# A change to a kernel

A Trainium2 kernel in raw Bass. Each change is traced through the code before it is run; then its result is given, and at the end why.

## The inputs

From the reference program:

~~~python
D_MODEL = 1024
BATCH = 1
SEQ = 512
DEPTH = 1
HEAD_DIM = 64
BRANCH_W = D_MODEL // 4
N_BRANCH = 4
N_HEADS = BRANCH_W // HEAD_DIM
SC_K = 3
SB_BLOCK = 128
SSM_GROUPS = 2
SSM_STATE = 64
SSM_CONV_K = 4
SSM_CHUNK = 256
SSM_CONV_DIM = BRANCH_W + 2 * SSM_GROUPS * SSM_STATE
MOBA_BLOCK = 256
MOBA_TOPK = 3
MOBA_QCHUNK = 128
SEQ_MULTIPLE = 256
FFN_HIDDEN = ((8 * D_MODEL + 3 * 256 - 1) // (3 * 256)) * 256
RMS_EPS = 1e-6
W_A_IN = 3 * BRANCH_W
W_B_IN = 3 * BRANCH_W
W_C_IN = BRANCH_W + SSM_CONV_DIM + N_HEADS
W_D_IN = 3 * BRANCH_W
W_G_IN = N_BRANCH * D_MODEL
IN_SPLITS = [W_A_IN, W_A_IN + W_B_IN, W_A_IN + W_B_IN + W_C_IN,
             W_A_IN + W_B_IN + W_C_IN + W_D_IN]
N_IN = W_A_IN + W_B_IN + W_C_IN + W_D_IN + W_G_IN
CHUNK = 64
EPS = 1e-6
ATT_HEADS = 16
ATT_KV_HEADS = 2
ATT_GROUP = ATT_HEADS // ATT_KV_HEADS
ATT_WIDTH = ATT_HEADS * HEAD_DIM
KV_WIDTH = ATT_KV_HEADS * HEAD_DIM
WINDOW = 128
WINDOW_CHUNKS = WINDOW // CHUNK
ROPE_THETA = 500000.0
def setup_inputs(seed=0):
    out = dict(first_inputs(seed))
    for name, value in second_inputs(seed + 1).items():
        if name != "x":
            out[name + "_2"] = value
    return out
def setup_inputs(seed=0):
    import zlib
    import numpy as np
    out = dict(_drawn_inputs(seed))
    spreads = {}
    factors = {'ssm_conv_b': 4.486,
     'ssm_norm_g': 6.155,
     'norm2_g': 4.616,
     'final_g': 2.75,
     'norm_g_2': 3.039,
     'b_merge_2': 24.563,
     'att_sinks_2': 64.0,
     'sg_b_2': 2.889,
     'sg_ln_g_2': 8.0,
     'sg_ln_b_2': 28.96}
    for name, (base, spread) in spreads.items():
        noise = np.random.default_rng([zlib.crc32(name.encode()), seed]).standard_normal(out[name].shape)
        drawn = base * np.exp(spread * noise) if base else spread * noise
        out[name] = __import__('jax').numpy.asarray(drawn.astype(out[name].dtype))
    for name, factor in factors.items():
        out[name] = (out[name] * factor).astype(out[name].dtype)
    return out
~~~

## The kernel

This version passes the check below. Parts that the changes do not touch are left out, as marked.

~~~python
import numpy as np
import concourse.bass as bass
from concourse import mybir
from contextlib import ExitStack
from dataclasses import dataclass
SEQ, DM = 512, 1024
P = 128
KD = DM // P
TT = SEQ // P
HEADS, DH = 4, 64
BW = HEADS * DH
FFN = 2816
# ... lines 13 to 16 left out
UC = 256
# ... lines 18 to 30 left out
for _n, _w in (("g1", 8), ("ca", 6), ("cw", 16), ("cb", 4), ("ng", 2), ("dsk", 2), ("g2", 8), ("fg", 8),
# ... lines 32 to 35 left out
NPAR = _at
# ... lines 37 to 55 left out
def build_program(nc, xt, par, cst1, cst2a, w_in, w_branch, w_o, w_gu, w_down, w_in2, sg_w, sg_b, ln_g,
# ... lines 57 to 62 left out
    with ctx:
# ... lines 64 to 67 left out
        def sem(name):
            if name not in sems:
                sems[name] = ctx.enter_context(nc.semaphore(name))
            return sems[name]
        raw = place("raw", [P, 2, 8, UC], 0)
        whi = place("whi", [P, 2, 8, UC], 16, f32r)
        wlo = place("wlo", [P, 2, 8, UC], 32, f32r)
# ... lines 75 to 77 left out
        xT = place("xT", [P, KD, SEQ], 60)
        hh = place("hh", [P, KD, SEQ], 76, f32r)
        hl = place("hl", [P, KD, SEQ], 92, f32r)
        c1 = place("c1", [P, 640], 108)
        ones_r = place("ones_r", [P, P], 110.5, f32r)
        prm = place("prm", [P, NPAR], 112)
# ... lines 84 to 176 left out
        y2h, y2l = hh, hl
# ... lines 178 to 213 left out
        ones = c1[:, 256:384]
        neg_strict = c1[:, 384:512]
        negmask = c1[:, 512:640]
        warm = place("warm", [P, P], U0)[:, :]
        def pcol(name, i, n=1):
            return prm[:, PAR[name][0] + i:PAR[name][0] + i + n]
# ... lines 220 to 233 left out
        mrl = sml[:, 144:148]
        wnm = sml[:, 148:156]
        wls = sml[:, 156:164]
        wsum = sml[:, 72:88]
        wmx = sml[:, 8:72].rearrange("p (m h e i) -> p m h e i", m=8, h=2, e=2)
        ln_sum = sml[:, 172:176]
        ln_neg = sml[:, 176:180]
        ln_sq = sml[:, 180:184]
        lrs = sml[:, 228:232]
        row_sq = sml[:, 172:180].rearrange("p (t h) -> p t h", h=2)
        row_b = sml[:, 180:184]
        row_sq2 = sml[:, 184:186]
        half_c = sml[:, 232:252]
        G = [ctx.enter_context(nc.psum_tensor(f"gemm{i}", [P, 512], f32)) for i in range(4)]
        mix01 = ctx.enter_context(nc.psum_tensor("mix01", [P, 1024], f32))
        M = [mix01[:, 0:512], mix01[:, 512:1024]] + [ctx.enter_context(nc.psum_tensor(f"mix{i}", [P, 512], f32)) for i in (2, 3)]
# ... lines 250 to 256 stand in the diff
        w_score = mix01[:, :].rearrange("p (h e c) -> p h e c", h=2, e=2)
        def w_min(v):
            return wnm[:, 4 * (v % 2):4 * (v % 2) + 4].rearrange("p (h e) -> p h e", h=2)
        def w_sums(v):
            return wsum[:, 8 * (v % 2):8 * (v % 2) + 8].rearrange("p (h e i) -> p h e i", h=2, e=2)
        def w_total(v):
            return wls[:, 4 * (v % 2):4 * (v % 2) + 4].rearrange("p (h e) -> p h e", h=2)
        def w_from(s):
            return P if s % TT == 0 else 0
        def za_tile(m):
            return za[:, m % 4, :] if m < 6 else za_last[:, m - 6, :]
        def as_f32(ap):
            return ap.bitcast(f32)
        def outer(row):
            return row.rearrange("p (c q) -> p c q", q=P)[:, 0::3, :]
        def halves(bank, row):
# ... lines 273 to 286 left out
        N_A, N_VV = 12, 8
        ORDER = (0, 2, 3, 1)
        N_B = 16
        n_b0, n_c0 = N_A, N_A + N_B
# ... lines 291 to 307 left out
        def tiles_before(n):
            return 2 * n + 2 * min(max(n - n_b0, 0), N_B)
# ... lines 310 to 333 left out
        def raw_block(u, f, k):
            return raw[:, u.n % 2, k * u.kt:(k + 1) * u.kt, f * P:(f + 1) * P]
# ... lines 336 to 379 left out
        BLOCK = {L_P1: whole(blk_v[0]), L_P5: [a[:, :, :] for a in blk_a], L_P2: whole(wide(raw, R3)), L_P3: whole(wide(raw, R2)),
                 L_P7: whole(blk_v[1]), L_P6: whole(blk_q), L_P4: whole(blk_w[R3])}
        LOW = {L_P1: whole(blk_v_lo[0]), L_P5: [a[:, :, :] for a in blk_a_lo], L_P2: whole(blk_r_lo[R3]), L_P3: whole(blk_r_lo[R2]),
               L_P7: whole(blk_v_lo[1]), L_P6: whole(blk_q_lo), L_P4: whole(wide(wlo, R3))}
        HIGH = {L_P1: x_hi[0], L_P5: wide(whi, R2), L_P2: wide(wlo, R2), L_P3: wide(whi, R3), L_P7: x_hi[1], L_P6: q_hi, L_P4: x_hi[0]}
# ... lines 385 to 389 left out
        N_SEVEN = len(SEVEN)
        C_END = SEVEN[-1].c0 + sums_of(SEVEN[-1].kind)
        p1_s, p5_s = (lambda t: blk_v[0][:, t, :]), (lambda t: blk_v[0][:, 2 + t, :])
        def kept(m):
            return slice(0, HALF if m < 4 else SEQ)
        K_GROUPS = (slice(0, 2), slice(2, 4))
        def later(ks):
            return slice(4 + ks.start, 4 + ks.stop)
        def raw_count(n):
            def dmas(m):
                return 2 if N_VV <= m < N_VV + 2 or n_b0 <= m < n_c0 or n_d0 <= m <= n_e0 else 1
            return 16 * sum(dmas(m) for m in range(n % 2, n + 1, 2))
        block = ctx.enter_context(nc.Block())
        @block.sync
        def _(sp):
            def load_x(i):
                sp.dma_start(xT[:, X_PIECES[i], :], xt[:, X_PIECES[i], :]).then_inc(sem(f"x_in{i}"), 16)
# ... lines 407 to 417 stand in the diff
                first_weights(q)
                load_x(q + 1)
            for n, c in enumerate(a_cols):
                if n >= 1:
                    slot_free(n)
                    if c is None:
                        for i, cv in enumerate((IN_VD, IN_VB)):
                            load(n, cols(w_in, cv, UC, 4 * (n - N_VV), 4), raw[:, n % 2, i::2, :])
                    else:
                        load(n, cols(w_in, c, UC))
                if n == 7:
                    sp.wait_ge(sem("ya"), 2)
                    sp.wait_ge(sem("silu"), 4)
                    for half, whole in ((bmx, bm), (cmx, cm)):
                        for to in (0, 64):
                            sp.dma_start(half[to:to + 64, :], whole[64 - to:P - to, :]).then_inc(sem("bc_swapped"), 16)
                    sp.wait_ge(sem("x_turned"), 1)
# ... lines 435 to 440 left out
                if n == 1:
                    sp.dma_start(c1[:, :], cst1).then_inc(sem("c1_in"), 16)
                    sp.dma_start(wdt_in[:, :, :], cols(w_in, IN_DT, HEADS)).then_inc(sem("wdt_in"), 16)
            def stream(n0, count, sources):
                with sp.Fori(0, count // 2) as i:
                    for j in range(2):
# ... lines 447 to 450 left out
                        sp.wait_ge(sem("lo_done"), 2 * u + 2 * (n0 - 1))
                        for src, dst in parts:
                            sp.dma_start(dst, src).then_inc(sem(f"raw_in{slot}"), 16)
            def tiles_of(w, c0, k0=0, k=KD, dst=raw, at=0):
# ... lines 455 to 461 left out
            for q, br in enumerate(ORDER[:2]):
                for u in range(4):
                    n = n_b0 + 4 * q + u
# ... lines 465 to 467 left out
                    if n == n_b0 + 1:
# ... lines 469 to 471 left out
                    if n == n_b0 + 5:
# ... lines 473 to 475 left out
            for q, br in enumerate(ORDER[2:], 2):
                stream(n_b0 + 4 * q, 4, both(tiles_of(w_in, IN_G + br * DM), tiles_of(w_branch[br], 0, 0, 2, raw_b)))
            stream(n_c0, 4, both(tiles_of(w_o, 0)))
            sp.wait_ge(sem("tile_done"), tiles_before(n_c0))
            for f, (n0, part, h0) in enumerate(ffn_units):
                half = part // 2
                stream(n0, part, lambda u, slot: [(cols(w_gu, (u + h0) * P + c, P), raw[:, slot, :, at:at + P])
                                                  for c, at in ((0, 0), (FFN, P))])
                def down_from(c0):
                    return both(tiles_of(w_down, c0, h0, half), tiles_of(w_down, c0, h0 + half, part - half, raw, half))
# ... lines 486 to 506 left out
            for k in (0, 4):
                load(n_e0, cols(w_in2, I2_K, UC, k, 4), raw[:, n_e0 % 2, k:k + 4])
            sp.wait_ge(sem("tile_done"), tiles_before(n_e0))
            sp.dma_start(wT[:, :, :], sg_w).then_inc(sem("wT_in"), 16)
            def stream_pairs(n0, first, second):
                with sp.Fori(0, 4) as p:
                    for j, (w, c0) in enumerate((first, second)):
# ... lines 514 to 516 left out
                        sp.wait_ge(sem("lo_done"), 4 * p + 2 * (n0 + j - 1))
                        sp.dma_start(raw[:, slot], src).then_inc(sem(f"raw_in{slot}"), 16)
# ... lines 519 to 545 left out
            def load_wide(u):
                slot = raw[:, (n_vs + u) % 2].rearrange("p (k a) c -> p k (a c)", a=2)
# ... lines 548 to 568 left out
            stream(n_gs + 6, 2, both(tiles_of(w_so, 2 * UC)))
            for i in range(2):
                slot_free(n_o2 + i)
                load(n_o2 + i, o2_block(4, 0) if i else o2_sums[SUM_4], wide(raw, (n_o2 + i) % 2))
            sp.wait_ge(sem("tile_done"), T_END)
            sp.wait_ge(sem("wT_in"), 208)
            sp.dma_start(blk_q[:, :, :], o2_sums[SUM_2]).then_inc(sem("wT_in"), 16)
            sp.dma_start(blk_w[R3][:, :, :], o2_block(4, 1)).then_inc(sem("wT_in"), 16)
            sp.wait_ge(sem("x_stored"), 128 + 64 * KD)
            for t in (2, 0, 1, 3):
                sp.dma_start(xr[t][:, :], x2_rows[t * P:(t + 1) * P, :]).then_inc(sem("rows_in"), 16)
            sp.wait_ge(sem("y2_sum"), KD)
            sp.dma_start(fg2b[:, :], fg2_row.partition_broadcast(P)).then_inc(sem("c2_in"), 16)
            for t, h, done, count in ((2, 0, "out_dve", 1), (2, 1, "out_act", 1), (3, 0, "out_dve", 2), (3, 1, "out_act", 2),
                                      (0, 0, "row_pre", 13), (0, 1, "out_dve", 3), (1, 1, "out_dve", 4)):
                sp.wait_ge(sem(done), count)
                sp.dma_start(out[t * P:(t + 1) * P, h * 512:(h + 1) * 512], xr[t][:, h * 512:(h + 1) * 512]).then_inc(sem("o_out"), 16)
# ... lines 586 to 592 stand in the diff
                    nc.gpsimd.tensor_tensor(a(wlo_b), a(raw_b), as_f32(a(whi_b)), ALU.subtract)
                for j in range(2):
# ... lines 595 to 601 stand in the diff
                        for s in range(2):
# ... lines 603 to 614 stand in the diff
            def plain_rest(u, b, f, k):
                return nc.gpsimd.tensor_tensor(part_of(wlo, u, b), raw_block(u, f, k), as_f32(part_of(whi, u, b)), sub)
            def first_rests(u):
                pool.wait_ge(sem("s_hi"), 5 * u.w + 1)
                plain_rest(u, A11, 0, 0)
                plain_rest(u, A12, 0, 1).then_inc(sem("lo_done"), 1)
            def fourth_rest(u):
                pool.wait_ge(sem("hi_done"), u.n + 1)
                pool.wait_ge(sem("s_made"), 3 * u.w + 3)
                plain_rest(u, A22, 1, 1).then_inc(sem("lo_done"), 1)
            def third_sum(u):
                pool.wait_ge(sem(f"raw_in{u.n % 2}"), raw_count(u.n))
                if u.w:
                    pool.wait_ge(sem("s3_lo"), u.w)
                nc.gpsimd.tensor_tensor(third_of(u), raw_block(u, 0, 0), raw_block(u, 1, 0), sub).then_inc(sem("s3_made"), 1)
            def third_rest(u):
                pool.wait_ge(sem("s_hi"), 5 * u.w + 4)
                nc.gpsimd.tensor_tensor(part_of(wlo, u, S3), third_of(u), as_f32(part_of(whi, u, S3)), sub)\
# ... lines 633 to 636 left out
            def seven_group(units, after):
# ... lines 638 to 644 left out
                for u, nx in zip(units, units[1:] + [None]):
# ... lines 646 to 655 left out
                    else:
                        rest(u.n + 1, (u.n + 1) % 2)
                after(units[-1])
            for f, (n0, part, h0) in enumerate(ffn_units):
                seven_group(HIDDEN[f], hidden)
                rests(n0 + part + 1, HIDDEN[f + 1][0].n if f < len(FFN_PARTS) - 1 else n_e0)
            def no_product(u):
                return
            rests(n_e0, n_ga)
            pool.wait_ge(sem("t_made"), 5)
            seven_group(SECOND, no_product)
            def block_rest(i):
                pool.wait_ge(sem("s_hi"), HIGH_AT[i])
                for k in range(4):
                    h, c = k // 2, k % 2
                    last = nc.gpsimd.tensor_tensor(LOW[i][h][:, c, :], BLOCK[i][h][:, c, :], as_f32(HIGH[i][:, k, :]), sub)
                last.then_inc(sem("s3_lo"), 1)
            rests(n_gs + 5, n_gs + 6)
            block_rest(L_P1)
            rests(n_gs + 6, N_UNITS)
# ... lines 676 to 722 left out
        def _(pe):
            mm = nc.tensor.matmul
            def gemm_fm(T, n, s, xh, xl, kts, col, first, whi_=whi, wlo_=wlo, hooks=None, ready=None):
# ... lines 726 to 729 left out
                if first:
                    pe.wait_ge(sem("hi_done"), n + 1)
# ... lines 732 to 739 left out
                if whi_ is whi:
                    pe.wait_ge(sem("lo_done"), 2 * n + 1 + col // P)
# ... lines 742 to 746 left out
            def wide_unit(n, half, T0, hook):
                s = n % 2
                for t in range(TT):
# ... lines 750 to 752 left out
                    if t == 0:
                        pe.wait_ge(sem("hi_done"), n + 1)
                    for i in range(4):
                        w = whi[:, s, 2 * i:2 * i + 2, :].rearrange("p a c -> p (a c)")
                        mm(o, hh[:, 4 * half + i, tok], w, start=(half == 0 and i == 0), stop=False)
                        mm(o, hl[:, 4 * half + i, tok], w, start=False, stop=False)
                    if t == 0:
                        pe.wait_ge(sem("lo_done"), 2 * n + 2)
                    for i in range(4):
                        w = wlo[:, s, 2 * i:2 * i + 2, :].rearrange("p a c -> p (a c)")
                        last = mm(o, hh[:, 4 * half + i, tok], w, start=False, stop=(half == 1 and i == 3))
                    if half == 1:
                        last.then_inc(sem("tile_done"), 1)
                    elif t == TT - 1:
                        last.then_inc(sem("half_done"), 1)
                    hook(t)
            def unit_fm(n, xh=hh, xl=hl, kts=KD, after=None, hooks=None, ready=None):
# ... lines 770 to 774 left out
            def unit_last_k(n, xh, xl, kts, ready, between=None, between_at=0, hooks=None):
                last_k, s = kts - 1, n % 2
                tiles = [(bank_of(tiles_before(n) + j), j * P) for j in range(2)]
                for j, (bank, col) in enumerate(tiles):
                    pe.wait_ge(sem("tile_free"), free_before(tiles_before(n) + j))
                    if j == 0:
                        pe.wait_ge(sem("hi_done"), n + 1)
                    for k in range(last_k):
                        if j == 0:
                            pe.wait_ge(sem(ready[0]), ready[1] + k + 1)
                        w = whi[:, s, k, col:col + P]
# ... lines 786 to 789 left out
                    pe.wait_ge(sem("lo_done"), 2 * n + 1 + j)
                    for k in range(last_k):
                        mm(bank[:, :], wlo[:, s, k, col:col + P], xh[:, k, :], start=False, stop=False)
                    if between and j == between_at:
                        between()
                pe.wait_ge(sem(ready[0]), ready[1] + kts)
                for bank, col in tiles:
                    w = whi[:, s, last_k, col:col + P]
                    mm(bank[:, :], w, xh[:, last_k, :], start=False, stop=False)
                    mm(bank[:, :], w, xl[:, last_k, :], start=False, stop=False)
                    mm(bank[:, :], wlo[:, s, last_k, col:col + P], xh[:, last_k, :], start=False, stop=True).then_inc(sem("tile_done"), 1)
            def first_unit():
                pe.wait_ge(sem("warm"), 1)
                for i in range(WARM):
                    mm(G[0][:, 0:P], warm, warm, start=True, stop=True)
                def products(w, x, k, start=False, stop=False):
                    for j in range(2):
                        last = mm(G[j][:, :], w[:, 0, k, j * P:(j + 1) * P], x[:, k, :], start=start, stop=stop)
# ... lines 808 to 827 stand in the diff
                pe.wait_ge(sem("sq_sum"), KD)
                mm(M[0][:, :], ones_r[:, :], x_sqh[:, :], start=True, stop=False)
                mm(M[0][:, :], ones_r[:, :], x_sql[:, :], start=False, stop=True).then_inc(sem("r_ps"), 1)
            def st_dt():
                pe.wait_ge(sem("wdt"), 1)
                for k in range(KD):
                    o = M[0][32 * (k % 4):32 * (k % 4) + 32, :]
                    last = mm(o, wdt[:, k, :], xT[:, k, :], start=(k < 4), stop=(k >= 4), tile_position=(0, 32 * (k % 4)))
                last.then_inc(sem("dt_ps"), 1)
            def st_dtT():
                pe.wait_ge(sem("dt_f"), 1)
                for t in range(TT):
                    last = nc.tensor.transpose(M[0][:, t * P:(t + 1) * P], dtf[:, t * P:(t + 1) * P], ident)
                last.then_inc(sem("dt_ps"), 1)
            def st_acs():
                pe.wait_ge(sem("adt"), 1)
                mm(M[3][:, 0:TT * HEADS], u_incl, adt, start=True, stop=False)
                pe.wait_ge(sem("adt"), 2)
                mm(M[3][:, HEADS:TT * HEADS], ones, adt_past, start=False, stop=True).then_inc(sem("acs_ps"), 1)
# ... lines 847 to 875 left out
            def st_mn(g):
                if g:
                    pe.wait_ge(sem("yrstd"), g)
                else:
                    pe.wait_ge(sem("warm"), 2)
                pe.wait_ge(sem("ysq_lo"), g + 1)
                mm(M[1][:, :], ones_r[:, :], msqh[:, g, :], start=True, stop=False)
                mm(M[1][:, :], ones_r[:, :], msql[:, g, :], start=False, stop=True).then_inc(sem("ysum_ps"), 1)
# ... lines 884 to 949 left out
            for n in range(N_A):
# ... lines 951 to 954 left out
                elif n == 0:
                    first_unit()
                elif n == 1:
                    gemm_fm(2, 1, 1, hh, hl, KD, 0, True)
                    gemm_fm(3, 1, 1, hh, hl, KD, P, False, hooks={4: sum_squares})
                else:
                    unit_fm(n, after=after)
            for i in range(N_B):
                n = n_b0 + i
                s = n % 2
                yhi, ylo = ((yh[0], yl[0]), (yh[1], yl[1]), (ydh, ydl), (yh[0], yl[0]))[i // 4]
                for j in range(2):
                    T = tiles_before(n) + 2 * j
                    gemm_fm(T, n, s, hh, hl, KD, j * P, j == 0)
# ... lines 969 to 975 left out
            def seven_products(u, x, ready):
# ... lines 977 to 979 left out
                def product(o, b, xi, lo_ready=None):
                    if b in ready:
                        pe.wait_ge(sem(ready[b][0]), ready[b][1])
                    for k in range(u.kt):
                        wk = part_of(whi, u, b)[:, k, :]
                        mm(o, wk, x(xi, k)[0], start=(k == 0), stop=False)
                        mm(o, wk, x(xi, k)[1], start=False, stop=False)
                    if lo_ready:
                        pe.wait_ge(sem("lo_done"), lo_ready)
                    for k in range(u.kt):
                        last = mm(o, part_of(wlo, u, b)[:, k, :], x(xi, k)[0], start=False, stop=(k == u.kt - 1))
# ... lines 991 to 1006 left out
                pe.wait_ge(sem("hi_done"), n + 1)
# ... lines 1008 to 1017 left out
            def normed(xi, k):
                if xi < 3:
                    kt, tok = ((k, slice(0, HALF)), (k + 4, slice(0, HALF)), (k + 4, slice(HALF, SEQ)))[xi]
                    return hh[:, kt, tok], hl[:, kt, tok]
                return t_hi[:, xi - 3, k, :], t_lo[xi - 3][:, k, :]
            for f, (n0, part, h0) in enumerate(ffn_units):
                if f == 0:
                    def sum_rows():
                        pe.wait_ge(sem("warm"), 2)
                        pe.wait_ge(sem("acc0_lo"), 2)
                        mm(M[0][:, :], ones_r[:, :], acc0h[:, :], start=True, stop=False)
                        mm(M[0][:, :], ones_r[:, :], acc0l[:, :], start=False, stop=True).then_inc(sem("norm_ps"), 1)
                    unit_last_k(n0, hh, hl, KD, ("h_lo", KD), sum_rows)
# ... lines 1031 to 1037 left out
            def sum_both():
                pe.wait_ge(sem("acc0_lo"), 6)
                for i in range(2):
                    mm(M[i][:, :], ones_r[:, :], acc12h[i][:, :], start=True, stop=False)
                    last = mm(M[i][:, :], ones_r[:, :], acc12l[i][:, :], start=False, stop=True)
                last.then_inc(sem("norm_ps"), 1)
            unit_last_k(n_e0, hh, hl, KD, ("h_lo", 2 * KD))
# ... lines 1045 to 1105 left out
            for p in range(4):
                n = n_qz + 2 * p
                for u in range(2):
                    for j in range(2):
                        gemm_fm(tiles_before(n + u) + j, n + u, (n + u) % 2, hh, hl, KD, j * P, j == 0,
# ... lines 1111 to 1119 left out
            def normed_2(xi, k):
                if xi < 3:
                    kt, tok = ((k, slice(0, HALF)), (k + 4, slice(0, HALF)), (k + 4, slice(HALF, SEQ)))[xi]
                    return hh[:, kt, tok], hl[:, kt, tok]
                if xi == 6:
                    return hh[:, k, HALF:], hl[:, k, HALF:]
# ... lines 1126 to 1173 left out
            last_product(L_P1, B1, hh[:, 0:4, left], hl[:, 0:4, left])
# ... lines 1175 to 1178 left out
            last_product(L_P2, B3, hh[:, 4:8, left], hl[:, 4:8, left])
            last_product(L_P3, B4, hh[:, 4:8, right], hl[:, 4:8, right])
# ... lines 1181 to 1185 left out
            last_product(L_P4, B3, hh[:, 0:4, right], hl[:, 0:4, right], tiles=1)
            pe.wait_ge(sem("c_sum"), C_END + 4)
            last_tile(L_P4, (B3[1], B4[1]), hh[:, 0:4, right], hl[:, 0:4, right])
        @block.scalar
        def _(act):
            fn = nc.scalar.activation
            def split(n, i=0):
# ... lines 1193 to 1195 left out
                if n in FIRST_HALF:
                    act.wait_ge(sem("half_done"), FIRST_HALF.index(n) + 1)
                elif n >= 2:
                    act.wait_ge(sem("tile_done"), 4 * i + tiles_before(n - 1))
                s = n % 2
                a = lambda t: t[:, s].rearrange("p k c -> p (k c)")
                if n_b0 <= n < n_c0:
                    fn(a(whi_b), a(raw_b), ACT.Copy)
                fn(a(whi), a(raw), ACT.Copy).then_inc(sem("hi_done"), 1)
            links = [0]
            def link(ins):
                links[0] += 1
                ins.then_inc(sem("act_link"), 1)
                act.wait_ge(sem("act_link"), links[0])
            def rsqrt(dst, mean_of, n):
                link(fn(dst, mean_of, ACT.Ln, scale=1.0 / n, bias=pcol("eps", 0)))
# ... lines 1212 to 1218 stand in the diff
            for m in range(KD):
                for i, piece in enumerate(X_PIECES):
                    if piece.start == m:
                        act.wait_ge(sem(f"x_in{i}"), 16)
                fn(hh[:, m, :], xT[:, m, :], ACT.Copy, scale=pcol("g1", m)).then_inc(sem("h_hi"), 1)
                q = (m + 1) // 2
                if m % 2 and q < 4:
                    act.wait_ge(sem(FIRST_IN[q]), 16)
                    if q == 1:
                        act.wait_ge(sem("first_hi"), 1)
                    fn(whi[:, 0, 2 * q:2 * q + 2], raw[:, 0, 2 * q:2 * q + 2], ACT.Copy).then_inc(sem("first_hi" if q < 3 else "hi_done"), 1)
            def squares(ms):
                for m in ms:
                    if m >= 5:
                        act.wait_ge(sem("sq_sum"), m - 4)
                    fn(M[m % 4][:, :] if m else x_sq[:, :], xT[:, m, :], ACT.Square).then_inc(sem("x_sq"), 1)
# ... lines 1235 to 1242 left out
            fn(ealog, pcol("alog", 0, 4), ACT.Exp).then_inc(sem("R"), 1)
# ... lines 1244 to 1346 left out
            for i in range(N_B):
                n = n_b0 + i
# ... lines 1349 to 1359 left out
            for p in range(4):
                for j in range(2):
# ... lines 1362 to 1367 left out
                    fn(hh[:, m, :], xT[:, m, :], ACT.Copy, scale=pcol("g2", m)).then_inc(sem("h_hi"), 1)
                    fn(SQ0[m % 2][:, :], xT[:, m, :], ACT.Square).then_inc(sem("sq12"), 1)
                    fn(hn[:, m, :], xT[:, m, :], ACT.Copy, scale=pcol("g2", m)).then_inc(sem("hn"), 1)
# ... lines 1371 to 1378 left out
            def first_his(u):
# ... lines 1380 to 1384 left out
                for b in ((A11, A12) if u.kt < 4 else (None,)):
                    if b is None:
                        last = fn(blocks(whi, u.base, A11, 2), raw[:, u.n % 2, :, 0:P], ACT.Copy)
                    else:
                        last = fn(part_of(whi, u, b), raw_block(u, 0, b), ACT.Copy)
                last.then_inc(sem("s_hi"), 1)
            def fourth_hi(u):
                if not u.first:
                    act.wait_ge(sem("part_ps"), 5 * u.w - 1)
                fn(part_of(whi, u, A22), raw_block(u, 1, 1), ACT.Copy).then_inc(sem("hi_done"), 1)
            def sum_hi(u, b):
# ... lines 1396 to 1400 left out
                elif b == S2:
# ... lines 1402 to 1407 left out
                elif b == S3:
# ... lines 1409 to 1415 left out
                fn(part_of(whi, u, b), src, ACT.Copy).then_inc(sem("s_hi"), 1)
# ... lines 1417 to 1422 left out
            def split_after(u):
# ... lines 1424 to 1426 left out
                fn(whi[:, n % 2], raw[:, n % 2], ACT.Copy).then_inc(sem("hi_done"), 1)
# ... lines 1428 to 1463 left out
            for f, (n0, part, h0) in enumerate(ffn_units):
# ... lines 1465 to 1486 left out
                for m in range(KD):
# ... lines 1488 to 1491 left out
                    fn(hh[:, m, :], xT[:, m, :], ACT.Copy, scale=fgng[:, m:m + 1]).then_inc(sem("h_hi"), 1)
                    if m % 2 and m < KD - 1:
                        split(n + 2)
                    fn(SQ1[m % 2][:, :], xT[:, m, :], ACT.Square)
                    fn(SQ2[m % 2][:, :], xT[:, m, :], ACT.Square, scale=pcol("fg", m)).then_inc(sem("sq12"), 1)
# ... lines 1497 to 1499 left out
            link(fn(r1[:, :], M[0][:, :], ACT.Ln, scale=1.0 / DM, bias=pcol("eps", 0)))
# ... lines 1501 to 1512 left out
            def w_exp(v):
# ... lines 1514 to 1522 left out
                for h in range(2):
                    last = fn(w_sums(v)[:, h, :, 1], w_min(v)[:, h, :], ACT.Exp, bias=pcol("sink", 2 * (v // 2) + h))
# ... lines 1525 to 1594 left out
            for high, src in zip(quadrants(hh), quadrants(hn2)):
# ... lines 1596 to 1606 left out
            def second_act(u):
                kind, p = second_of(u)
                for j in range(2):
# ... lines 1610 to 1612 left out
                    elif kind == "z":
                        fn(zb[:, j, :], zb[:, j, :], ACT.Silu).then_inc(sem("zs_act"), 1)
                    else:
                        g = tiles2(out_of(u))[:, j, :]
                        fn(g, g, ACT.Sigmoid, bias=pcol("bm", (8 if kind == "g" else 0) + 2 * p + j)).then_inc(sem("gm_act"), 1)
# ... lines 1618 to 1724 left out
        def _(dve):
            v = nc.vector
            tt, ts, stt = v.tensor_tensor, v.tensor_scalar, v.scalar_tensor_tensor
# ... lines 1728 to 1732 left out
            def tile_ready(T):
                dve.wait_ge(sem("tile_done"), T + 1)
            def scaled(T, dst, scale=None):
                tile_ready(T)
                if scale is None:
                    ins = tt(dst, bank_of(T)[:, :], R[:, :], ALU.mult)
                else:
                    ins = stt(out=dst, in0=bank_of(T)[:, :], scalar=scale, in1=R[:, :], op0=ALU.mult, op1=ALU.mult)
                ins.then_inc(sem("tile_free"), 1)
                dve.wait_ge(sem("tile_free"), T + 1)
            def scaled_tm(T, dsts, w):
                tile_ready(T)
                for i, (t, dst) in enumerate(dsts):
                    last = ts(dst, G[T % 4][:, i * w:(i + 1) * w], rcol[:, t:t + 1], None, ALU.mult)
                last.then_inc(sem("tile_free"), 1)
            v.memset(warm, 0.0).then_inc(sem("warm"), 1)
# ... lines 1749 to 1764 stand in the diff
            tt(fgng, pcol("fg", 0, 8), pcol("ng2", 0, 8), ALU.mult)
            v.memset(cbuf[:, :, 0:2], 0.0)
            link(v.memset(xbuf[:, :, 0:3], 0.0))
            link(v.memset(wdt[:, :, :], 0.0))
            dve.wait_ge(sem("wdt_in"), 16)
            tt(wdt[:, :, 0:HEADS], wdt_in[:, :, :], pcol("g1", 0, KD).unsqueeze(2).broadcast_to((P, KD, HEADS)), ALU.mult)\
                .then_inc(sem("wdt"), 1)
            def conv_a(f):
                link(tt(cbuf[:, f, 2:], cbuf[:, f, 2:], xa[:, f, :], ALU.mult))
                link(ts(xa[:, f, :], cbuf[:, f, 0:SEQ], pcol("ca", f), None, ALU.mult))
                for k in (1, 2):
                    link(stt(out=xa[:, f, :], in0=cbuf[:, f, k:k + SEQ], scalar=pcol("ca", 2 * k + f), in1=xa[:, f, :],
                             op0=ALU.mult, op1=ALU.add))
                tt(xa[:, f, :], xa[:, f, :], bgate[:, f, :], ALU.mult).then_inc(sem("ya"), 1)
            def silu_out(i, dst, val):
                dve.wait_ge(sem("sig"), i + 1)
                stt(out=dst, in0=etmp[:, :], scalar=1.0, in1=val, op0=ALU.add, op1=ALU.mult).then_inc(sem("silu"), 1)
            conv_dst = [xs[:, 0, :], xs[:, 1, :], bm[:, :], cm[:, :]]
            def conv_c(f):
                d = conv_dst[f]
                link(ts(d, xbuf[:, f, 0:SEQ], half_c[:, f:f + 1], half_c[:, 16 + f:17 + f], ALU.mult, ALU.add))
                for k in (1, 2, 3):
                    last = stt(out=d, in0=xbuf[:, f, k:k + SEQ], scalar=half_c[:, 4 * k + f:4 * k + f + 1], in1=d, op0=ALU.mult, op1=ALU.add)
# ... lines 1788 to 1793 left out
            def st_dtT():
# ... lines 1795 to 1797 left out
                tt(by_head, by_head, pcol("dtb", 0, 4).unsqueeze(1).broadcast_to((P, TT, HEADS)), ALU.add).then_inc(sem("dt_f"), 1)
# ... lines 1799 to 1807 left out
                for d in (15, 13, 11, 9, 7, 5, 3):
                    link(stt(out=dtq, in0=dtq, scalar=1.0 / d, in1=dts2, op0=ALU.add, op1=ALU.mult))
                link(stt(out=dtq, in0=dtq, scalar=1.0, in1=dts, op0=ALU.add, op1=ALU.mult))
                link(ts(dtv, dtv, 0.0, None, ALU.max))
                link(stt(out=dtv, in0=dtq, scalar=2.0, in1=dtv, op0=ALU.mult, op1=ALU.add))
                dve.wait_ge(sem("R"), 2)
                stt(out=adt.rearrange("p (t h) -> p t h", h=HEADS), in0=dtv.rearrange("p (t h) -> p t h", h=HEADS), scalar=-1.0,
# ... lines 1815 to 1851 left out
            def st_mh2(h):
# ... lines 1853 to 1855 left out
                for part, acc in halves(M[0], xs[r, f, :]):
                    last = stt(out=part, in0=part, scalar=prm[r, PAR["dsk"][0] + f:PAR["dsk"][0] + f + 1], in1=acc, op0=ALU.mult, op1=ALU.add)
# ... lines 1858 to 1862 left out
            def st_ml(g):
                dve.wait_ge(sem("y_sq"), 2 * g + 2)
                tt(msql[:, g, :], msq[:, g, :], as_f32(msqh[:, g, :]), ALU.subtract).then_inc(sem("ysq_lo"), 1)
            def st_mn(g):
                dve.wait_ge(sem("yrstd"), g + 1)
                stt(out=sz[:, g, :], in0=sz[:, g, :], scalar=pcol("ng", g), in1=mrs[:, g, :], op0=ALU.mult, op1=ALU.mult)\
                    .then_inc(sem("yn"), 1)
                dve.wait_ge(sem("yc_hi"), g + 1)
                tt(yl[1][:, g, :], sz[:, g, :], as_f32(yh[1][:, g, :]), ALU.subtract).then_inc(sem("yc_lo"), 1)
# ... lines 1872 to 1891 left out
            def out_lo(hi_name, dst_h, dst_l, name, h):
                f, r = h // 2, head_rows(h)
                dve.wait_ge(sem(hi_name), h + 1)
                his = halves(M[3], as_f32(dst_h[r, f, :]))
# ... lines 1896 to 1931 left out
            for n in range(N_A):
                for j in range(2):
# ... lines 1934 to 1936 left out
                    elif n == 1:
# ... lines 1938 to 1942 left out
                    elif n == 2:
                        scaled(T, cbuf[:, j, 2:])
                        if j == 1:
                            for f in range(2):
                                conv_a(f)
                            for f in range(2):
                                dve.wait_ge(sem("ya_hi"), f + 1)
                                tt(yl[0][:, f, :], xa[:, f, :], as_f32(yh[0][:, f, :]), ALU.subtract).then_inc(sem("ya_lo"), 1)
                    elif n in (3, 4):
# ... lines 1952 to 1954 left out
                    elif n == 5:
                        scaled(T, sz[:, j, :], 0.5)
                    elif n in (6, 10):
                        scaled(T, (qd if n == 6 else qb)[:, j, :], DH ** -0.5)
                    elif n in (7, 11):
                        scaled(T, (kd if n == 7 else kb)[:, j, :])
                    elif n == N_VV + 1:
# ... lines 1962 to 1972 left out
            for i in range(N_B):
                n, br = n_b0 + i, i // 4
                for j in range(2):
                    t, T = 2 * i + j, tiles_before(n_b0 + i) + 2 * j
# ... lines 1977 to 1981 left out
                    if br == 0:
                        stt(out=merged[:, m, :], in0=g, scalar=1.0, in1=G[(T + 1) % 4][:, :], op0=ALU.add, op1=ALU.mult)\
                            .then_inc(sem("tile_free"), 1)
                    else:
                        stt(out=g, in0=g, scalar=1.0, in1=G[(T + 1) % 4][:, :], op0=ALU.add, op1=ALU.mult)\
# ... lines 1987 to 1989 left out
                        if br == 3:
                            last.then_inc(sem("m_sum"), 1)
                            for mm_ in ([m - 1] if m else []) + ([m] if m == KD - 1 else []):
                                dve.wait_ge(sem("m_hi"), mm_ + 1)
                                stt(out=ml[:, mm_, :], in0=merged[:, mm_, :], scalar=0.5, in1=as_f32(mh[:, mm_, :]),
# ... lines 1995 to 2004 left out
            def add_residual(T, m):
                tile_ready(T)
                tt(xT[:, m, :], xT[:, m, :], G[T % 4][:, :], ALU.add).then_inc(sem("tile_free"), 1)
            for m in range(KD):
                add_residual(tiles_before(n_c0) + m, m)
                dve.wait_ge(sem("h_hi"), KD + m + 1)
                stt(out=hl[:, m, :], in0=xT[:, m, :], scalar=pcol("g2", m), in1=as_f32(hh[:, m, :]),
                    op0=ALU.mult, op1=ALU.subtract).then_inc(sem("h_lo"), 1)
# ... lines 2013 to 2020 left out
            tt(acc0l[:, :], acc0[:, :], as_f32(acc0h[:, :]), ALU.subtract).then_inc(sem("acc0_lo"), 1)
# ... lines 2022 to 2027 left out
            def t_rest(i):
                dve.wait_ge(sem("t_hi"), (1, 2, 4, 3)[i])
                tt(t_lo[i][:, :, :], t_sum[i][:, :, :], as_f32(t_hi[:, i]), ALU.subtract).then_inc(sem("t_lo"), 1)
# ... lines 2031 to 2033 left out
            def add_down(T, m):
                tile_ready(T)
                link(tt(G[T % 4][:, :], G[T % 4][:, :], R[:, :], ALU.mult))
                tt(xT[:, m, :], xT[:, m, :], G[T % 4][:, :], ALU.add).then_inc(sem("tile_free"), 1)
# ... lines 2038 to 2046 left out
            def first_hidden_lo(n, h):
                dve.wait_ge(sem("act_hi"), h + 1)
                tt(al[:, h, :], fu_t[:, n % 2, :], as_f32(ah[:, h, :]), ALU.subtract).then_inc(sem("act_lo"), 1)
# ... lines 2050 to 2057 left out
            def sum_rest(u, b):
                hi = {S1: 2, S2: 3, S4: 5}[b]
                dve.wait_ge(sem("s_hi"), 5 * u.w + hi)
                tt(part_of(wlo, u, b), sum_view(u, b), as_f32(part_of(whi, u, b)), ALU.subtract).then_inc(sem("s_lo"), 1)
# ... lines 2062 to 2064 left out
            def hidden_lo(u):
                h = hidden_of(u)
                dve.wait_ge(sem("act_hi"), h + 1)
                tt(al[:, h - ffn_h0(u), :], up_of(u), as_f32(ah[:, h - ffn_h0(u), :]), ALU.subtract).then_inc(sem("act_lo"), 1)
# ... lines 2069 to 2118 left out
            for f, (n0, part, h0) in enumerate(ffn_units):
# ... lines 2120 to 2157 left out
                for m in range(KD):
# ... lines 2159 to 2161 left out
                    dve.wait_ge(sem("h_hi"), 2 * KD + m + 1)
                    stt(out=hl[:, m, :], in0=xT[:, m, :], scalar=fgng[:, m:m + 1], in1=as_f32(hh[:, m, :]),
                        op0=ALU.mult, op1=ALU.subtract).then_inc(sem("h_lo"), 1)
# ... lines 2165 to 2171 left out
            for i, acc in enumerate((acc1, acc2)):
                dve.wait_ge(sem("acc0_lo"), 3 + i)
                tt(acc12l[i][:, :], acc[:, :], as_f32(acc12h[i][:, :]), ALU.subtract).then_inc(sem("acc0_lo"), 1)
# ... lines 2175 to 2187 left out
            stt(out=key_s[:, :], in0=G[T % 4][:, :], scalar=DH ** -0.5, in1=cs2[:, 1, :], op0=ALU.mult, op1=ALU.mult)\
                .then_inc(sem("key_s"), 1)
            for kv in range(2):
                for half in range(2):
                    r = slice(64 * kv, 64 * kv + 64)
                    last = stt(out=k2[64 * half:64 * half + 64, kv, :], in0=G[T % 4][r, :], scalar=DH ** -0.5, in1=cs2[r, 0, :],
# ... lines 2194 to 2200 left out
            def attention_consts():
                v.memset(w_score[0:64, :, :, 192:256], NEG)
                v.memset(w_score[64:P, :, :, 0:64], NEG)
                for e in range(2):
                    last = ts(wmx[:, :, :, e, 1], pcol("sink", 0, 16).rearrange("p (m h) -> p m h", h=2), -1.0, None, ALU.mult)
# ... lines 2206 to 2238 left out
            def w_rest(m):
                dve.wait_ge(sem("at_hi"), m + 1)
                tt(atl[:, m, :], att_t[:, :], as_f32(ath[:, m, :]), ALU.subtract).then_inc(sem("at_lo"), 1)
# ... lines 2242 to 2256 left out
            def gate_attention(p):
                for m in (2 * p, 2 * p + 1):
                    dve.wait_ge(sem("za_e"), m + 1)
                    stt(out=za_tile(m), in0=za_e[:, m % 2, :], scalar=1.0, in1=za_tile(m), op0=ALU.add, op1=ALU.mult)\
                        .then_inc(sem("za"), 1)
                dve.wait_ge(sem("za"), 2 * p + 2)
            for p in range(4):
# ... lines 2264 to 2280 left out
                def turn_x(m):
# ... lines 2282 to 2284 left out
                    v.transpose(x_turned[m % 4][:, :], xT[:, m, :]).then_inc(sem("x_turned"), 1)
                def scale_x(j):
                    m = 2 * p + j
                    stt(out=xT[:, m, :], in0=xT[:, m, :], scalar=pcol("fg", m), in1=r1[:, :], op0=ALU.mult, op1=ALU.mult)\
# ... lines 2289 to 2340 left out
            def layer_norm_first(t):
                dve.wait_ge(sem("ln_rs"), 1)
                link(stt(out=vg[:, t, :], in0=vg[:, t, :], scalar=ln_neg[:, t:t + 1], in1=lng[:, :], op0=ALU.add, op1=ALU.mult))
            def layer_norm_second(t):
                stt(out=vg[:, t, :], in0=vg[:, t, :], scalar=lrs[:, t:t + 1], in1=lnb[:, :], op0=ALU.mult, op1=ALU.add)\
                    .then_inc(sem("vb_ready"), 1)
            def normed_input():
                for k in range(KD):
                    if k == 4:
                        layer_norm_means()
                    last = stt(out=hn2[:, k, :], in0=xT[:, k, :], scalar=pcol("ng2", k), in1=r2[:, :], op0=ALU.mult, op1=ALU.mult)
# ... lines 2352 to 2359 left out
            def input_rests():
                for i in range(3):
                    dve.wait_ge(sem("t_hi"), i + 5)
                    tt(u_lo[:, i], u_sum[:, i], as_f32(u_hi[:, i]), ALU.subtract).then_inc(sem("t_lo"), 1)
            def split_rest(i):
                dve.wait_ge(sem("t_hi"), i + 8)
                tt(quadrants(hl)[i], quadrants(hn2)[i], as_f32(quadrants(hh)[i]), ALU.subtract).then_inc(sem("t_lo"), 1)
# ... lines 2367 to 2402 left out
            def mixed_rests(p):
                for m in (2 * p, 2 * p + 1):
                    dve.wait_ge(sem("sg_hi"), m + 1)
                    tt(sgl[:, m, :], sgt[:, m % 2, :], as_f32(sgh[:, m, :]), ALU.subtract).then_inc(sem("sg_lo"), 1)
            def mixed_before(u):
# ... lines 2408 to 2410 left out
                elif kind == "u":
# ... lines 2412 to 2414 left out
                elif kind == "g" and p == 0:
                    mixed_rests(3)
            def mixed_after(u):
# ... lines 2418 to 2420 left out
                elif kind == "z":
# ... lines 2422 to 2429 left out
            def gated_rest(m):
                dve.wait_ge(sem("y2_hi"), m + 1)
                tt(y2l[:, m, kept(m)], y2[:, m, kept(m)], as_f32(y2h[:, m, kept(m)]), ALU.subtract).then_inc(sem("y2_lo"), 1)
# ... lines 2433 to 2438 left out
            def late_rests(g):
                ks = K_GROUPS[g]
                dve.wait_ge(sem("t_hi"), 16 + 3 * g)
                for i in (1, 2):
                    tt(o_lo[i][:, ks], o_sum[i][:, ks], as_f32(u_hi[:, i, ks]), ALU.subtract).then_inc(sem("t_lo"), 1)
                tt(y2l[:, ks, HALF:], y2[:, ks, HALF:], as_f32(y2h[:, ks, HALF:]), ALU.subtract).then_inc(sem("t_lo"), 1)
            def block_rest(i):
                dve.wait_ge(sem("s_hi"), HIGH_AT[i])
                for h in range(2):
                    last = tt(LOW[i][h], BLOCK[i][h], as_f32(HIGH[i][:, 2 * h:2 * h + 2, :]), ALU.subtract)
# ... lines 2449 to 2453 left out
            def first_rest(g):
                ks = slice(2 * g, 2 * g + 2)
                dve.wait_ge(sem("t_hi"), 12 + g)
                tt(o_lo[0][:, ks], o_sum[0][:, ks], as_f32(u_hi[:, 0, ks]), ALU.subtract).then_inc(sem("t_lo"), 1)
            seven_group(SECOND, lambda u: None, mixed_before, (), mixed_after)
            for g in range(2):
                gated_tile(2 * g)
                gated_rest(2 * g)
                if g:
                    first_rest(0)
# ... lines 2464 to 2468 left out
            first_rest(1)
# ... lines 2470 to 2490 left out
            def row_out(t, h, root):
                dve.wait_ge(sem("R2"), root)
                o = half_of(t, h)
                stt(out=o, in0=o, scalar=rcol[:, t:t + 1], in1=fg2b[:, h * 512:(h + 1) * 512], op0=ALU.mult, op1=ALU.mult)\
# ... lines 2495 to 2522 left out
            stt(out=row_b[:, 1:2], in0=row_sq2[:, 0:1], scalar=1.0 / DM, in1=row_b[:, 1:2], op0=ALU.mult, op1=ALU.add)\
# ... lines 2524 to 2526 left out
def constants():
    i = np.arange(P)
    f = np.float32
    cst1 = np.concatenate([np.eye(P, dtype=f), (i[:, None] <= i[None, :]).astype(f), np.ones((P, P), f),
# ... lines 2531 to 2535 left out
    cos, sin = np.ones((64, SEQ), f), np.zeros((64, SEQ), f)
# ... lines 2537 to 2540 left out
def kernel(x, norm1_g, w_in, conv_a_w, ssm_conv_w, ssm_conv_b, ssm_dt_bias, ssm_a_log, ssm_d, ssm_norm_g, w_branch,
# ... lines 2542 to 2547 left out
    par = np.ascontiguousarray(np.concatenate([
# ... lines 2549 to 2554 left out
    arrays = {
        "xt": a(x)[0].T.reshape(KD, P, SEQ).transpose(1, 0, 2), "par": par, "cst1": cst1, "cst2a": cst2a, "w_in": a(w_in)[0], "w_branch": a(w_branch)[0],
# ... lines 2557 to 2568 left out
~~~

## The check

Each version is built for the chip and then run in the instruction-level simulator with its race detector on. The run must end, and the outputs must be finite and agree with the reference within bounds. A version can fail by a data race, a semaphore race, a deadlock, NaN or inf, wrong values, a read of memory that it has not written, or a refusal by the build. The simulator fills memory that was never written with NaN and refuses most reads of bytes that still belong to an earlier tile. The race detector takes semaphore waits and drains, with what follows from them, as order. Queue order serves between TensorE's matmuls and transposes, except in the row-tile case below; on another engine it does not order a compute instruction's write after an earlier compute instruction's read, whatever the distance. It also counts as data races, when nothing orders them, two engines on one PSUM bank and 32-partition quadrant, reads included; two matmuls from different row tiles of one tiling mode into one bank and quadrant; and two Pool instructions in which different Q7 cores both read or both write the same 16 partitions, the cores being counted from each operand's start partition. A wait on an engine's compute instruction covers its earlier compute instructions. Most reads of SBUF or PSUM bytes last written under another tensor's name are refused, padding included.

## Change 1, to the kernel above

~~~diff
--- before.py
+++ after.py
@@ -250,7 +250,7 @@
         SQ0, SQ1, SQ2 = M[0:2], M[0:2], M[2:4]
         X_PIECES = (slice(0, 1), slice(1, 2), slice(2, 4), slice(4, 6), slice(6, 8))
         FIRST_IN = ("first_raw0", "first_raw1", "first_raw2", "raw_in0")
-        WARM = 9
+        WARM = 10
         STEPS = KD * TT
         W_AT = ((12,), (4, 20), (12,), (4, 20))
         W_END = STEPS + 5
@@ -407,11 +407,14 @@
             def load(n, src, dst=None):
                 sp.dma_start(raw[:, n % 2] if dst is None else dst, src).then_inc(sem(f"raw_in{n % 2}"), 16)
             def slot_free(n):
-                if n >= 2:
+                if n == 2:
+                    sp.wait_ge(sem("first_lo"), 4)
+                elif n > 2:
                     sp.wait_ge(sem("lo_done"), 2 * (n - 1))
             a_cols = (IN_XA, IN_BG, IN_CG, IN_X, IN_BC, IN_Z, IN_QD, IN_KD, None, None, IN_QB, IN_KB)
             def first_weights(q):
                 sp.dma_start(raw[:, 0, 2 * q:2 * q + 2], cols(w_in, IN_XA, UC, 2 * q, 2)).then_inc(sem(FIRST_IN[q]), 16)
+            sp.dma_start(prm[:, :], par).then_inc(sem("start_in"), 16)
             load_x(0)
             load_x(1)
             for q in range(1, 4):
@@ -586,7 +589,7 @@
             sp.wait_ge(sem("o_out"), 256)
         @block.gpsimd
         def _(pool):
-            def rest(n, s, with_b=False):
+            def rest(n, s, with_b=False, up=1):
                 pool.wait_ge(sem("hi_done"), n + 1)
                 if with_b:
                     a = lambda t: t[:, s].rearrange("p k c -> p (k c)")
@@ -595,7 +598,7 @@
                     for k in (0, 4):
                         a = lambda t: t[:, s, k:k + 4, j * P:(j + 1) * P]
                         last = nc.gpsimd.tensor_tensor(a(wlo), a(raw), as_f32(a(whi)), ALU.subtract)
-                    last.then_inc(sem("lo_done"), 1)
+                    last.then_inc(sem("lo_done"), 1 if j else up)
             def rests(n0, n1, with_b=False):
                 if (n1 - n0) // 2:
                     with pool.Fori(0, (n1 - n0) // 2) as i:
@@ -603,12 +606,8 @@
                             rest(2 * i + n0 + s, (n0 + s) % 2, with_b)
                 if (n1 - n0) % 2:
                     rest(n1 - 1, (n1 - 1) % 2, with_b)
-            for q in range(4):
-                pool.wait_ge(sem("first_hi" if q < 3 else "hi_done"), q + 1 if q < 3 else 1)
-                a = lambda t: t[:, 0, 2 * q:2 * q + 2]
-                last = nc.gpsimd.tensor_tensor(a(wlo), a(raw), as_f32(a(whi)), ALU.subtract)
-                last.then_inc(sem("lo_done" if q % 2 else "first_lo"), 1)
-            rests(1, n_b0)
+            rest(1, 1, up=3)
+            rests(2, n_b0)
             rests(n_b0, n_c0, True)
             rests(n_c0, HIDDEN[0][0].n)
             sub, mult = ALU.subtract, ALU.mult
@@ -808,20 +807,21 @@
                         if stop:
                             last.then_inc(sem("tile_done"), 1)
                 def low_products(q):
-                    pe.wait_ge(sem("lo_done" if q % 2 else "first_lo"), q // 2 + 1)
+                    pe.wait_ge(sem("first_lo"), q + 1)
                     for k in (2 * q, 2 * q + 1):
-                        products(wlo, hh, k, stop=(k == KD - 1))
+                        products(wlo, hh, k)
                 for q in range(4):
                     pe.wait_ge(sem("first_hi" if q < 3 else "hi_done"), q + 1 if q < 3 else 1)
                     for k in (2 * q, 2 * q + 1):
                         pe.wait_ge(sem("h_hi"), k + 1)
                         products(whi, hh, k, start=(k == 0))
                     if q:
-                        low_products(q - 1)
+                        low_products(q)
                     for k in (2 * q, 2 * q + 1):
                         pe.wait_ge(sem("h_lo"), k + 1)
-                        products(whi, hl, k)
-                low_products(3)
+                        products(whi, hl, k, stop=(k == KD - 1))
+                    if not q:
+                        low_products(q)
             def sum_squares():
                 pe.wait_ge(sem("c1_in"), 16)
                 pe.wait_ge(sem("warm"), 2)
@@ -1212,7 +1212,6 @@
                 return fn(dst, dst, ACT.Exp, scale=-0.5)
             def sigmoid(dst, src, scale=1.0):
                 return fn(dst, src, ACT.Tanh, scale=scale)
-            act.dma_start(prm[:, :], par).then_inc(sem("start_in"), 16)
             act.dma_start(raw[:, 0, 0:2], cols(w_in, IN_XA, UC, 0, 2)).then_inc(sem(FIRST_IN[0]), 16)
             act.preload_act_table_set(EXP_LN)
             act.wait_ge(sem("start_in"), 16)
@@ -1749,16 +1748,25 @@
             dve.wait_ge(sem(FIRST_IN[0]), 16)
             v.tensor_copy(whi[:, 0, 0:2], raw[:, 0, 0:2]).then_inc(sem("first_hi"), 1)
             dve.wait_ge(sem("start_in"), 16)
-            for m in range(KD):
-                dve.wait_ge(sem("h_hi"), m + 1)
-                stt(out=hl[:, m, :], in0=xT[:, m, :], scalar=pcol("g1", m), in1=as_f32(hh[:, m, :]),
-                    op0=ALU.mult, op1=ALU.subtract).then_inc(sem("h_lo"), 1)
-            dve.wait_ge(sem("c1_in"), 16)
-            v.tensor_copy(ones_r[:, :], ones).then_inc(sem("warm"), 1)
+            def first_rest(q):
+                dve.wait_ge(sem("first_hi" if q < 3 else "hi_done"), q + 1 if q < 3 else 1)
+                tt(wlo[:, 0, 2 * q:2 * q + 2], raw[:, 0, 2 * q:2 * q + 2], as_f32(whi[:, 0, 2 * q:2 * q + 2]), ALU.subtract)\
+                    .then_inc(sem("first_lo"), 1)
+            for q in range(4):
+                if q:
+                    first_rest(q)
+                for m in (2 * q, 2 * q + 1):
+                    dve.wait_ge(sem("h_hi"), m + 1)
+                    stt(out=hl[:, m, :], in0=xT[:, m, :], scalar=pcol("g1", m), in1=as_f32(hh[:, m, :]),
+                        op0=ALU.mult, op1=ALU.subtract).then_inc(sem("h_lo"), 1)
+                if not q:
+                    first_rest(q)
             for m in range(1, KD):
                 dve.wait_ge(sem("x_sq"), m + 1)
                 tt(x_sq[:, :], x_sq[:, :], M[m % 4][:, :], ALU.add).then_inc(sem("sq_sum"), 1)
                 dve.wait_ge(sem("sq_sum"), m)
+            dve.wait_ge(sem("c1_in"), 16)
+            v.tensor_copy(ones_r[:, :], ones).then_inc(sem("warm"), 1)
             dve.wait_ge(sem("x_sq"), KD + 1)
             tt(x_sql[:, :], x_sq[:, :], as_f32(x_sqh[:, :]), ALU.subtract).then_inc(sem("sq_sum"), 1)
             ts(half_c, pcol("cw", 0, 20), 0.5, None, ALU.mult)
~~~

### Trace

1. Hunks in order.
- `WARM` goes from 9 to 10: one more warm matmul into `G[0]`.
- `slot_free(2)` waits on `first_lo` 4 instead of `lo_done` 2. Larger n is unchanged.
- `prm` is loaded from the SP queue instead of ACT, with the same semaphore `start_in`.
- Pool `rest` gains `up`, which is the j=0 increment of `lo_done`.
- The Pool loop over unit 0's four weight pieces is gone. `rest(1, 1, up=3)` and `rests(2, n_b0)` replace `rests(1, n_b0)`.
- `first_unit` on PE waits on `first_lo` q+1, runs the low products earlier, and moves `stop` to the `hl` products.
- DVE makes the `wlo` pieces of unit 0 between the `hl` pieces. The `ones_r` copy moves after the `sq_sum` loop.

2. `lo_done` counts. Before, unit 0 gave 2 (q=1 and q=3) and each later unit gave 2. Now unit 0 gives none. Unit 1 gives 3 at j=0 and 1 at j=1, for values 3 and 4, since `1 if j else up` is `up` at j=0. The PE wait for unit 1 is `2 * n + 1 + col // P`: 3 for column 0 and 4 for column P, each met by the half it names. Unit 2 then gives 5 and 6, against PE waits 5 and 6. Unit 11 ends at 24, as before. All increments come from Pool in order, and no printed wait on `lo_done` below 3 remains.

3. Loop coverage. `rests(2, 12)` runs (12-2)//2 = 5 trips of `rest(2 * i + n0 + s, (n0 + s) % 2, with_b)`: units 2 and 3 first (slots 0, 1), 6 and 7 in the middle, 10 and 11 last. The remainder is 0. With `rest(1, 1, up=3)`, units 1 to 11 are covered once each. `up` defaults to 1 elsewhere.

4. Is an increment of 3 on a compute instruction legal? The Trainium skill's overview states compute semaphores increment by 1, contrasted with 16 for DMA. The Bass rule words it as "Can increment by 1". Neither names a check that refuses 3, and `then_inc` takes the amount as an argument. No printed compute instruction of the passing code uses another amount, so this remains a residual doubt about the build.

5. DVE's new pieces, trip by trip. `tensor_copy` of piece 0 brings `first_hi` to 1. After the `start_in` wait, q=0 waits `h_hi` 1 and 2, writes `hl` 0 and 1, then `first_rest(0)` waits `first_hi` 1, its own copy's completion, so the same-engine read of `whi` is ordered. Raw piece 0 was waited for with `FIRST_IN[0]` on this queue. At q=1, `first_hi` 2 comes from ACT at m=1, which had waited `FIRST_IN[1]`; raw 2:4 and `whi` 2:4 are thus ordered. At q=2, ACT gives 3 at m=3. At q=3, `hi_done` 1 comes from ACT at m=5, after `raw_in0` 16. ACT's first increment waits `first_hi` 1, so the DVE and ACT increments cannot swap.

6. Deadlock among ACT, DVE and PE? ACT's loop needs `x_in`, the raw pieces and `first_hi` 1, and nothing made by the new DVE subtractions. DVE needs only ACT and DMA. PE at q needs `first_lo` q+1 and `h_lo` 2q+2. For q=1, DVE issues `first_rest(1)`, then `hl` 2 and 3. PE waits for `first_lo` 2, then `h_lo` 3 and 4: all arrive. For q=0 PE takes `h_lo` 1 and 2, then `first_lo` 1, the same order as DVE. No cycle.

7. Sums in `G[0]` and `G[1]`. `start` is on k=0 of `whi`×`hh`, the first matmul after the warm ones. The three products each run k=0..7: low pieces 0, 1, 2, 3 are taken at q=0..3. `stop` falls on k=7 of `whi`×`hl`, and at q=3 the low products precede it, so it is last for both banks. `tile_done` still rises by 2. `low_products` no longer passes a stop, so there is no double count. The extra warm matmul is overwritten by the `start`.

8. Reuse of slot 0. `load(2)` overwrites `raw[:, 0]`. `first_lo` 4 covers DVE's four subtractions and its earlier copy, and the fourth waited `hi_done` 1, covering ACT's three reads. The next `raw_in0` increments therefore also follow ACT's wait for 16. `split(2)` writes `whi` slot 0 after `tile_done` 2; those matmuls follow PE's `first_lo` 4, so DVE's reads of `whi` are done. Pool `rest(2)` writes `wlo` slot 0 after `hi_done` 3, hence after `split(2)`, PE's reads and DVE's writes. `load(3)` waits `lo_done` 4, the end of unit 1.

9. Unit 1 on Pool. `pool.wait_ge(sem("hi_done"), n + 1)` is 2, so unit 1's `whi` and raw are in. Slot 1 of `wlo` is first written here. Operands start at partition 0, so no two Q7 cores meet on one partition block.

10. `prm` on SP. It is the first SP DMA, onto bytes nothing has used; ACT and DVE wait `start_in` 16 before `pcol`. DMA completion alone serves as order here, so changing the queue costs nothing.

11. `ones_r` after the `sq_sum` loop. Could the loop need it? It reads `x_sq` and the M banks; ACT's `squares` waits only `sq_sum` m-4. `sum_squares` on PE waits `warm` 2, then `sq_sum` 8; DVE gives `warm` 2 after `sq_sum` 7, then the low part gives 8. `c1_in` is sent in SP's n=1 trip, ahead of `slot_free(2)`. Lines 1235-1242 on ACT are left out; the printed order has no need of `ones_r` before `sq_sum` is complete. PE's read of `ones_r` still sits behind `warm` 2.

12. Name and operands. `first_rest` is defined twice in the DVE function, but the early calls run before the later `def first_rest(g)`, which serves the calls beneath it. The new `tt` has [P, 2, 256] views of `wlo`, `raw` and `as_f32(whi)`, all in SBUF from partition 0, so the vector engine's different-quadrant hazard does not arise.

13. Weighing. No printed access lacks an order, and the counts and accumulated terms agree. The riskiest new access is DVE writing `wlo` slot 0 ahead of Pool's `rest(2)`; it is closed by `pe.wait_ge(sem("first_lo"), q + 1)` leading to `tile_done`, `split(2)` and `hi_done`. The increment of 3 is the remaining doubt. The forecast is a pass.

Verdict before the run: it passes the check (chance of passing: 87 in 100).

### Result

The version passed the check.

## Why change 1 passed

A near version failed with a semaphore race:

~~~text
SemaphoreRace: Pool (I-996) increments semaphore 112:lo_done from 2 to 3 and is not ordered after PE (I-1744)'s wait for it >= 1, which can be met by DVE (I-12103) (incremented it to 1) and also by this update: on hardware the wait may pass after either.
~~~

From that version to this one:

~~~diff
--- before.py
+++ after.py
@@ -408,5 +408,7 @@
                 sp.dma_start(raw[:, n % 2] if dst is None else dst, src).then_inc(sem(f"raw_in{n % 2}"), 16)
             def slot_free(n):
-                if n >= 2:
+                if n == 2:
+                    sp.wait_ge(sem("first_lo"), 4)
+                elif n > 2:
                     sp.wait_ge(sem("lo_done"), 2 * (n - 1))
             a_cols = (IN_XA, IN_BG, IN_CG, IN_X, IN_BC, IN_Z, IN_QD, IN_KD, None, None, IN_QB, IN_KB)
@@ -588,5 +590,5 @@
         @block.gpsimd
         def _(pool):
-            def rest(n, s, with_b=False):
+            def rest(n, s, with_b=False, up=1):
                 pool.wait_ge(sem("hi_done"), n + 1)
                 if with_b:
@@ -597,5 +599,5 @@
                         a = lambda t: t[:, s, k:k + 4, j * P:(j + 1) * P]
                         last = nc.gpsimd.tensor_tensor(a(wlo), a(raw), as_f32(a(whi)), ALU.subtract)
-                    last.then_inc(sem("lo_done"), 1)
+                    last.then_inc(sem("lo_done"), 1 if j else up)
             def rests(n0, n1, with_b=False):
                 if (n1 - n0) // 2:
@@ -605,5 +607,6 @@
                 if (n1 - n0) % 2:
                     rest(n1 - 1, (n1 - 1) % 2, with_b)
-            rests(1, n_b0)
+            rest(1, 1, up=3)
+            rests(2, n_b0)
             rests(n_b0, n_c0, True)
             rests(n_c0, HIDDEN[0][0].n)
@@ -805,5 +808,5 @@
                             last.then_inc(sem("tile_done"), 1)
                 def low_products(q):
-                    pe.wait_ge(sem("lo_done" if q % 2 else "first_lo"), q // 2 + 1)
+                    pe.wait_ge(sem("first_lo"), q + 1)
                     for k in (2 * q, 2 * q + 1):
                         products(wlo, hh, k)
@@ -1749,5 +1752,5 @@
                 dve.wait_ge(sem("first_hi" if q < 3 else "hi_done"), q + 1 if q < 3 else 1)
                 tt(wlo[:, 0, 2 * q:2 * q + 2], raw[:, 0, 2 * q:2 * q + 2], as_f32(whi[:, 0, 2 * q:2 * q + 2]), ALU.subtract)\
-                    .then_inc(sem("lo_done" if q % 2 else "first_lo"), 1)
+                    .then_inc(sem("first_lo"), 1)
             for q in range(4):
                 if q:
~~~

It could most easily have broken at `lo_done`. When the unit-0 subtractions moved to DVE, unit 1's Pool `rest` kept its own `hi_done` wait, which nothing printed orders after those subtractions or after PE's waits for them.

The near version shows this. DVE incremented `"lo_done" if q % 2 else "first_lo"`, while PE's `low_products(1)` waited for `lo_done` 1 (`q // 2 + 1`). Its message names that wait, DVE's increment to 1, and Pool's increment "from 2 to 3". Pool could raise the semaphore first, so PE might read `wlo` before DVE had written it.

In this version DVE raises only `first_lo`, and PE's `pe.wait_ge(sem("first_lo"), q + 1)` can be met by nothing else. `slot_free(2)` likewise waits for `first_lo` 4. Every printed `lo_done` increment is Pool's. `rest(1, 1, up=3)` brings it to 3 and then 4, so the constants `2 * n + 1 + col // P` and `2 * (n - 1)` still hold.

In the original kernel the same PE wait was safe because Pool alone made all four pieces and the later `rest` increments, in one stream. The rule that fits the message and both passing versions is this: an increment that can meet a wait must be ordered after that wait, or after the increment meant to meet it.

The trace in hindsight. The forecast was right. Step 2 decided it: "All increments come from Pool in order", with unit 1 giving 3 and 4; step 5 checked the one printed unit-0 semaphore that two engines still raise, `first_hi`. Step 2 does not spell out that mixing DVE into `lo_done` would be the race, but its count rules it out. The result settles step 4's doubt for the build and simulator: an increment of 3 was accepted; a chip was not run. Step 11 rested partly on left-out ACT lines and said so.

To carry over. When part of a semaphore's work moves to another engine, list who increments it and check whether an unordered increment could meet an earlier wait. If so, give the moved work its own semaphore and recount the old one's constants.
